# Software-pipelining the input preparation and early quarters of the second feed-forward block, with fixed engine order over the whole stretch

A Trainium2 kernel in Tile, reviewed for correctness before it was run.

## The reference

~~~python
import math
import jax
import jax.numpy as jnp
from jax import lax
import numpy as np
D_MODEL = 1024
BATCH = 1
SEQ = 256
DEPTH = 1
CTX_LEN = 256
GRID_W = 64
N_HEADS = 8
HEAD_DIM = 64
D_ATTN = N_HEADS * 2 * HEAD_DIM
D_HYENA = D_MODEL
SHORT_CONV = 3
FILTER_EMB = 33
FILTER_ORDER = 64
DECAY_TARGET = 1e-2
FAST_DECAY_PCT = 0.3
SLOW_DECAY_PCT = 1.5
D_FF = 2816
ROPE_THETA = 10000.0
Q_BLOCK = 128
N_MOD = 9
N_PROJ = 3 * D_HYENA + 3 * D_ATTN + 2 * D_MODEL
SPLITS = (3 * D_HYENA, 3 * D_HYENA + D_ATTN, 3 * D_HYENA + 2 * D_ATTN, 3 * D_HYENA + 3 * D_ATTN)
EPS = 1e-6
kernel_name = 'hybrid_hyena_diffattn_macaron_dit_layer'
def rmsnorm(x, g):
    xf = x.astype(jnp.float32)
    y = xf * lax.rsqrt(jnp.mean(xf * xf, axis=-1, keepdims=True) + EPS)
    return (y * g.astype(jnp.float32)).astype(x.dtype)
def modulate(x, shift, scale):
    return x * (1.0 + scale) + shift
def swiglu(x, w_in, w_out):
    gate, up = jnp.split(x @ w_in, 2, axis=-1)
    return (jax.nn.silu(gate) * up) @ w_out
def ffn_half(s, shift, scale, gate, g_pre, g_post, w_in, w_out):
    h = swiglu(modulate(rmsnorm(s, g_pre), shift, scale), w_in, w_out)
    return s + 0.5 * gate * rmsnorm(h, g_post)
def short_conv(x, w, b):
    L = x.shape[1]
    pad = SHORT_CONV // 2
    xp = jnp.pad(x, ((0, 0), (pad, pad), (0, 0)))
    return sum(xp[:, j:j + L] * w[j] for j in range(SHORT_CONV)) + b
def hyena_kernel(L, w1, b1, w2, b2, w3, b3, w4, freq):
    f32 = jnp.float32
    bands = (FILTER_EMB - 1) // 2
    t = jnp.linspace(0.0, 1.0, L, dtype=f32)[:, None]
    w = 2.0 * math.pi * jnp.arange(L, dtype=f32)[:, None] / L
    f = jnp.linspace(1e-4, bands - 1, bands, dtype=f32)[None, :]
    z = jnp.concatenate([t, jnp.cos(f * w), -jnp.sin(f * w)], axis=-1)
    h = jnp.sin(freq * (z @ w1 + b1))
    h = jnp.sin(freq * (h @ w2 + b2))
    h = jnp.sin(freq * (h @ w3 + b3))
    h = (h @ w4).astype(f32)
    deltas = jnp.linspace(math.log(DECAY_TARGET) / SLOW_DECAY_PCT,
                          math.log(DECAY_TARGET) / FAST_DECAY_PCT, D_HYENA, dtype=f32)
    decay = jnp.exp(-t * jnp.abs(deltas))
    h_fwd, h_bwd = jnp.split(h, 2, axis=-1)
    h_fwd = h_fwd * decay
    h_bwd = h_bwd * decay
    k = jnp.concatenate([h_fwd, jnp.zeros_like(h_fwd[:1]), h_bwd[:0:-1]], axis=0)
    return k / (jnp.sum(jnp.abs(k), axis=0, keepdims=True) + EPS)
def bidir_long_conv(u, k):
    L = u.shape[1]
    uf = jnp.fft.rfft(u.astype(jnp.float32), n=2 * L, axis=1)
    kf = jnp.fft.rfft(k, n=2 * L, axis=0)
    y = jnp.fft.irfft(uf * kf[None], n=2 * L, axis=1)[:, :L]
    return y.astype(u.dtype)
def hyena_branch(z_hy, conv_w, conv_b, filt, hy_bias):
    z = short_conv(z_hy, conv_w, conv_b)
    x0, x1, v = jnp.split(z, 3, axis=-1)
    k = hyena_kernel(z.shape[1], *filt)
    u = v * x1
    y = bidir_long_conv(u, k) + u * hy_bias
    return y * x0
def axial_rope_tables(L):
    rows = L // GRID_W
    r, col = jnp.meshgrid(jnp.arange(rows), jnp.arange(GRID_W), indexing='ij')
    r = r.reshape(-1).astype(jnp.float32)
    col = col.reshape(-1).astype(jnp.float32)
    half = HEAD_DIM // 2
    inv = ROPE_THETA ** (-jnp.arange(0, half, 2, dtype=jnp.float32) / half)
    ang = jnp.stack([r[:, None] * inv, col[:, None] * inv], axis=1)
    return jnp.cos(ang), jnp.sin(ang)
def apply_axial_rope(x, cos, sin):
    B, L = x.shape[:2]
    xr = x.reshape(B, L, N_HEADS, 2, 2, 2, HEAD_DIM // 4)
    x0, x1 = xr[..., 0, :], xr[..., 1, :]
    c = cos[None, :, None, None]
    s = sin[None, :, None, None]
    out = jnp.stack([x0 * c - x1 * s, x0 * s + x1 * c], axis=-2)
    return out.reshape(x.shape).astype(x.dtype)
def diff_attention(q, k, v, lam):
    B, L = q.shape[:2]
    nb = L // Q_BLOCK
    qb = jnp.moveaxis(q.reshape(B, nb, Q_BLOCK, N_HEADS, 2, HEAD_DIM), 1, 0)
    def block(qblk):
        s = jnp.einsum('bqhmd,bkhmd->bhmqk', qblk, k).astype(jnp.float32) * (HEAD_DIM ** -0.5)
        p = jax.nn.softmax(s, axis=-1)
        p = p[:, :, 0] - lam * p[:, :, 1]
        return jnp.einsum('bhqk,bkhe->bqhe', p.astype(v.dtype), v)
    o = lax.map(block, qb)
    return jnp.moveaxis(o, 0, 1).reshape(B, L, N_HEADS, 2 * HEAD_DIM)
def context_kv(h, w_in):
    B, L = h.shape[:2]
    k, v = jnp.split(h @ w_in[:, SPLITS[1]:SPLITS[3]], 2, axis=-1)
    return k.reshape(B, L, N_HEADS, 2, HEAD_DIM), v.reshape(B, L, N_HEADS, 2 * HEAD_DIM)
def token_mixer(h, w_in, conv_w, conv_b, filt, hy_bias, lam, lam_init, subln_g,
                w_hy_out, w_da_out, w_o, rope, ctx_kv):
    B, L = h.shape[:2]
    z_hy, q, k, v, gates = jnp.split(h @ w_in, SPLITS, axis=-1)
    y_hy = hyena_branch(z_hy, conv_w, conv_b, filt, hy_bias) @ w_hy_out
    q = q.reshape(B, L, N_HEADS, 2, HEAD_DIM)
    k = k.reshape(B, L, N_HEADS, 2, HEAD_DIM)
    v = v.reshape(B, L, N_HEADS, 2 * HEAD_DIM)
    if rope is not None:
        q = apply_axial_rope(q, *rope)
        k = apply_axial_rope(k, *rope)
    if ctx_kv is not None:
        k = jnp.concatenate([k, ctx_kv[0]], axis=1)
        v = jnp.concatenate([v, ctx_kv[1]], axis=1)
    o = diff_attention(q, k, v, lam)
    o = rmsnorm(o, subln_g) * (1.0 - lam_init)
    y_da = o.reshape(B, L, D_ATTN) @ w_da_out
    g_hy, g_da = jnp.split(jax.nn.sigmoid(gates), 2, axis=-1)
    return (g_hy * y_hy + g_da * y_da) @ w_o
def setup_inputs(seed: int = 0) -> dict:
    key = jax.random.key(seed)
    ks = jax.random.split(key, 32)
    f32 = jnp.float32
    def nrm(k, shape, scale):
        return jax.random.normal(k, shape, f32) * scale
    return {
        'x': nrm(ks[0], (BATCH, SEQ, D_MODEL), 1.0),
        'c': nrm(ks[1], (BATCH, D_MODEL), 1.0),
        'ctx': nrm(ks[2], (BATCH, CTX_LEN, D_MODEL), 1.0),
        'c_ctx': nrm(ks[3], (D_MODEL,), 1.0),
        'w_ada': nrm(ks[4], (DEPTH, D_MODEL, N_MOD * D_MODEL), 0.5 * D_MODEL ** -0.5),
        'b_ada': nrm(ks[5], (DEPTH, N_MOD * D_MODEL), 0.01),
        'norm_g': 1.0 + nrm(ks[6], (DEPTH, 6, D_MODEL), 0.02),
        'w_ff_in': nrm(ks[7], (DEPTH, 2, D_MODEL, 2 * D_FF), D_MODEL ** -0.5),
        'w_ff_out': nrm(ks[8], (DEPTH, 2, D_FF, D_MODEL), D_FF ** -0.5),
        'w_in': nrm(ks[9], (DEPTH, D_MODEL, N_PROJ), D_MODEL ** -0.5),
        'hy_conv_w': nrm(ks[10], (DEPTH, SHORT_CONV, 3 * D_HYENA), SHORT_CONV ** -0.5),
        'hy_conv_b': nrm(ks[11], (DEPTH, 3 * D_HYENA), 0.01),
        'filt_w1': nrm(ks[12], (DEPTH, FILTER_EMB, FILTER_ORDER), FILTER_EMB ** -0.5),
        'filt_b1': nrm(ks[13], (DEPTH, FILTER_ORDER), 0.1),
        'filt_w2': nrm(ks[14], (DEPTH, FILTER_ORDER, FILTER_ORDER), FILTER_ORDER ** -0.5),
        'filt_b2': nrm(ks[15], (DEPTH, FILTER_ORDER), 0.1),
        'filt_w3': nrm(ks[16], (DEPTH, FILTER_ORDER, FILTER_ORDER), FILTER_ORDER ** -0.5),
        'filt_b3': nrm(ks[17], (DEPTH, FILTER_ORDER), 0.1),
        'filt_w4': nrm(ks[18], (DEPTH, FILTER_ORDER, 2 * D_HYENA), FILTER_ORDER ** -0.5),
        'filt_freq': 1.0 + nrm(ks[19], (DEPTH, FILTER_ORDER), 0.01),
        'hy_bias': nrm(ks[20], (DEPTH, D_HYENA), 0.1),
        'lambda_q1': nrm(ks[21], (DEPTH, HEAD_DIM), 0.1),
        'lambda_k1': nrm(ks[22], (DEPTH, HEAD_DIM), 0.1),
        'lambda_q2': nrm(ks[23], (DEPTH, HEAD_DIM), 0.1),
        'lambda_k2': nrm(ks[24], (DEPTH, HEAD_DIM), 0.1),
        'subln_g': 1.0 + nrm(ks[25], (DEPTH, 2 * HEAD_DIM), 0.02),
        'w_hy_out': nrm(ks[26], (DEPTH, D_HYENA, D_MODEL), D_HYENA ** -0.5),
        'w_da_out': nrm(ks[27], (DEPTH, D_ATTN, D_MODEL), D_ATTN ** -0.5),
        'w_o': nrm(ks[28], (DEPTH, D_MODEL, D_MODEL), D_MODEL ** -0.5),
    }
def reference(x, c, ctx, c_ctx, w_ada, b_ada, norm_g, w_ff_in, w_ff_out, w_in,
              hy_conv_w, hy_conv_b, filt_w1, filt_b1, filt_w2, filt_b2, filt_w3, filt_b3,
              filt_w4, filt_freq, hy_bias, lambda_q1, lambda_k1, lambda_q2, lambda_k2,
              subln_g, w_hy_out, w_da_out, w_o):
    rope = axial_rope_tables(x.shape[1])
    xs, cs = x, ctx
    for l in range(DEPTH):
        lam_init = 0.8 - 0.6 * math.exp(-0.3 * l)
        lam = (jnp.exp(jnp.sum(lambda_q1[l] * lambda_k1[l]).astype(jnp.float32))
               - jnp.exp(jnp.sum(lambda_q2[l] * lambda_k2[l]).astype(jnp.float32)) + lam_init)
        mod_x = jnp.split((jax.nn.silu(c) @ w_ada[l] + b_ada[l])[:, None, :], N_MOD, axis=-1)
        mod_c = jnp.split((jax.nn.silu(c_ctx) @ w_ada[l] + b_ada[l])[None, None, :], N_MOD, axis=-1)
        g = norm_g[l]
        filt = (filt_w1[l], filt_b1[l], filt_w2[l], filt_b2[l], filt_w3[l], filt_b3[l],
                filt_w4[l], filt_freq[l])
        mixer_params = (w_in[l], hy_conv_w[l], hy_conv_b[l], filt, hy_bias[l], lam, lam_init,
                        subln_g[l], w_hy_out[l], w_da_out[l], w_o[l])
        xs = ffn_half(xs, mod_x[0], mod_x[1], mod_x[2], g[0], g[1], w_ff_in[l, 0], w_ff_out[l, 0])
        cs = ffn_half(cs, mod_c[0], mod_c[1], mod_c[2], g[0], g[1], w_ff_in[l, 0], w_ff_out[l, 0])
        hx = modulate(rmsnorm(xs, g[2]), mod_x[3], mod_x[4])
        hc = modulate(rmsnorm(cs, g[2]), mod_c[3], mod_c[4])
        y = token_mixer(hx, *mixer_params, rope, context_kv(hc, w_in[l]))
        xs = xs + mod_x[5] * rmsnorm(y, g[3])
        if l < DEPTH - 1:
            yc = token_mixer(hc, *mixer_params, None, None)
            cs = cs + mod_c[5] * rmsnorm(yc, g[3])
            cs = ffn_half(cs, mod_c[6], mod_c[7], mod_c[8], g[4], g[5], w_ff_in[l, 1], w_ff_out[l, 1])
        xs = ffn_half(xs, mod_x[6], mod_x[7], mod_x[8], g[4], g[5], w_ff_in[l, 1], w_ff_out[l, 1])
    return xs
_drawn_inputs = setup_inputs
def setup_inputs(seed=0):
    import zlib
    import numpy as np
    out = dict(_drawn_inputs(seed))
    spreads = {}
    factors = {'b_ada': 3.279,
     'norm_g': 5.021,
     'hy_conv_b': 8.0,
     'filt_b1': 7.565,
     'filt_b2': 7.394,
     'filt_b3': 5.297,
     'filt_freq': 8.0,
     'lambda_q1': 8.0,
     'lambda_k1': 8.0,
     'lambda_q2': 3.217,
     'subln_g': 8.0}
    for name, (base, spread) in spreads.items():
        noise = np.random.default_rng([zlib.crc32(name.encode()), seed]).standard_normal(out[name].shape)
        drawn = base * np.exp(spread * noise) if base else spread * noise
        out[name] = jnp.asarray(drawn.astype(out[name].dtype))
    for name, factor in factors.items():
        out[name] = (out[name] * factor).astype(out[name].dtype)
    return out
~~~

## The kernel before

This version passed the check below.

Parts that the change does not touch are left out, as marked.

~~~python
import math
from contextlib import ExitStack
import numpy as np
import concourse.bass as bass
import concourse.tile as tile
from concourse import mybir
from concourse._compat import with_exitstack
F32 = mybir.dt.float32
F32R = mybir.dt.float32r
I32 = mybir.dt.int32
AF = mybir.ActivationFunctionType
ALU = mybir.AluOpType
AX = mybir.AxisListType
P = 128
D = 1024
KT = D // P
SEQ = 256
CTX = 256
T2 = SEQ + CTX
DFF = 2816
FT = DFF // P
NH = 8
EPS = 1e-6
GROUPS1 = [(0, 7), (7, 14), (14, 22)]
NE, NE2 = 3, 5
MAGIC = 12582912.0
# ... lines 27 to 29 left out
PI_BELOW = 3.1415925
NRAW, NG, NT = 4, 34, 13
WARM, WARM2, WARM3, WARM4 = 9, 2, 5, 5
NF, NF1 = 4, 2
ADA = [([0] * 3 + [2, 2, 1, 2], [1] * 8), ([3] * 5 + [4] * 2, [1] * 8), ([1] * 8, [0] * 8), ([1] * 2 + [0] * 6, [0] * 8)]
V_C, V_CC, V_NG, V_BA, V_CW, V_CB, V_HB, V_SG = 0, 8, 16, 64, 136, 208, 232, 240
V_LQ1, V_LK1, V_LQ2, V_LK2, V_FB, V_FF, V_MASK = 241, 242, 243, 244, 245, 248, 249
NV = 250
class InOrder:
    pin = True
    def __init__(self, tc, engine, always=False):
        self.tc, self.engine, self.always = tc, engine, always
    def __getattr__(self, name):
        op = getattr(self.engine, name)
        def issue(*args, **kwargs):
            r = op(*args, **kwargs)
            return self.tc.keep_in_program_order(r) if InOrder.pin or self.always else r
        return issue
@with_exitstack
def tile_layer(ctx: ExitStack, tc: tile.TileContext, A: dict, out: bass.AP):
    nc = tc.nc
    PSUM = bass.MemoryType.PSUM
    act, dve, pe = (InOrder(tc, e) for e in (nc.scalar, nc.vector, nc.tensor))
    dve_late, act_late = InOrder(tc, nc.vector, True), InOrder(tc, nc.scalar, True)
    const = ctx.enter_context(tc.tile_pool(name="const", bufs=1))
    wp = ctx.enter_context(tc.tile_pool(name="wp", bufs=3))
    gp = ctx.enter_context(tc.tile_pool(name="gp", bufs=1))
    pp = ctx.enter_context(tc.tile_pool(name="pp", bufs=8, space=PSUM))
    dram = ctx.enter_context(tc.tile_pool(name="dram", bufs=1, space=bass.MemoryType.DRAM))
    def ps(name):
        return pp.tile([P, 512], F32, tag="ps", name=name)
    def G(name, dt=F32):
        return gp.tile([P, 512], dt, tag="g", bufs=NG, name=name)
    def T(name, dt=F32):
        return gp.tile([P, 512], dt, tag="t", bufs=NT, name=name)
    def S(name, n, bufs=4):
        return gp.tile([P, n], F32, tag=f"s{n}", bufs=bufs, name=name)
# ... lines 67 to 74 left out
    vec = const.tile([P, NV], F32, name="vec")
    ident = const.tile([P, P], F32, name="ident")
    rn = const.tile([P, KT], F32, name="rn")
    sc = const.tile([P, 34], F32, name="sc")
    ch = const.tile([P, KT, 4], F32R, name="ch")
    c4 = const.tile([P, NF, 4], F32, name="c4")
    xs = const.tile([P, KT, SEQ], F32, name="xs")
    hh = const.tile([P, KT, T2], F32R, name="hh")
    hl = const.tile([P, KT, T2], F32R, name="hl")
    ones = const.tile([P, P], F32, name="ones")
    modall = const.tile([P, 2, 72], F32, name="modall")
    modx, modc = modall[:, 0, :], modall[:, 1, :]
    sel = const.tile([4, 2], F32, name="sel")
    lamc = const.tile([P, 2], F32, name="lamc")
    gsall = const.tile([P, 2, KT], F32, name="gsall")
    ssum = const.tile([P, 2 * NH], F32, name="ssum")
    ssq = const.tile([P, 184], F32, name="ssq")
    mhalf = const.tile([P, 8], F32, name="mhalf")
    rowdram = dram.tile([2, KT, P], F32, name="rowdram")
    kdram = dram.tile([P, 2, 4, 512], F32, name="kdram")
# ... lines 95 to 106 left out
    for h in range(NH):
        heads.append(("win", 24 + h))
        heads.append(("win", 32 + h))
        if h < 4:
            for d in (2 * h, 2 * h + 1):
                heads += [("win", 48 + d), ("whyo", d)]
        else:
            heads.append(("win", 56 + h - 4))
    for d in range(4, 8):
        heads += [("win", 56 + d), ("wdao", 0, d - 4)]
# ... lines 117 to 144 left out
    def prefetch(upto, raw_upto):
        while len(raws) < min(raw_upto, len(plan)):
            src = source(plan[len(raws)])
            raw = wp.tile([P, 1024], F32, tag="raw", bufs=NRAW, name="raw")
            n = src.shape[1] * src.shape[2]
            nc.sync.dma_start(raw[:, :n].rearrange("p (k n) -> p k n", k=src.shape[1]), src)
            raws.append((raw, n))
        while len(ready) < min(upto, len(plan)):
            raw, n = raws[len(ready)]
            pool, bufs = (wt[0], 2) if plan[len(ready)] in held else (wp, 3)
            wh = pool.tile([P, 1024], F32R, tag="wh", bufs=bufs, name="wh")
            wl = pool.tile([P, 1024], F32R, tag="wl", bufs=bufs, name="wl")
            split(raw[:, :n], wh[:, :n], wl[:, :n])
            ready.append((wh, wl))
    def W(*u, ahead=3):
        i = at[0]
# ... lines 161 to 164 left out
        return w
    side = []
    def pump(n=1):
        for _ in range(n):
            for g in list(side):
                try:
                    next(g)
                except StopIteration:
                    side.remove(g)
    def drain():
        while side:
            pump()
    def split(src, hi, lo):
        act.activation(hi, src, AF.Copy)
        dve.tensor_tensor(lo, src, hi.bitcast(F32), ALU.subtract)
    def mm3(o, ah, al, bh, bl, start, stop):
        pe.matmul(o, lhsT=ah, rhs=bh, start=start, stop=False)
        pe.matmul(o, lhsT=ah, rhs=bl, start=False, stop=False)
        pe.matmul(o, lhsT=al, rhs=bh, start=False, stop=stop)
    def quarter(q, outs, w, n, j0=0):
        for lo in range(2):
            for k in range(2):
                kk = 2 * q + k
                for j, o in enumerate(outs, j0):
                    c = slice((2 * j + k) * P, (2 * j + k + 1) * P)
                    if lo:
                        pe.matmul(o, lhsT=w[0][:, c], rhs=hl[:, kk, 0:n], start=False, stop=kk == KT - 1)
                    else:
                        pe.matmul(o, lhsT=w[0][:, c], rhs=hh[:, kk, 0:n], start=kk == 0, stop=False)
                        pe.matmul(o, lhsT=w[1][:, c], rhs=hh[:, kk, 0:n], start=False, stop=False)
    def project_pairs(o, w, pairs):
        n = len(pairs)
        for k in range(n):
            c = slice(k * P, (k + 1) * P)
            t = pairs[k].shape[1] // 2
            if k < n - 1:
                pe.matmul(o, lhsT=w[0][:, c], rhs=pairs[k], start=k == 0, stop=False)
            pe.matmul(o[:, :t], lhsT=w[1][:, c], rhs=pairs[k][:, :t], start=False, stop=False)
            if k == n - 1:
                pe.matmul(o, lhsT=w[0][:, c], rhs=pairs[k], start=False, stop=True)
    def both(o, dst):
        t = o.shape[1] // 2
# ... lines 207 to 272 left out
    def ffn_in(w, c, t0, t1):
        pg = []
        for g in range(2):
            o = ps("ffi")[:, :t1 - t0]
            project(o, W(w, c, g), tokens(t0, t1))
            pg.append(o)
            if g == 0:
                pump()
# ... lines 281 to 319 left out
    fp = s1.enter_context(tc.tile_pool(name="fp", bufs=1))
    cb2 = [fp.tile([P, D], F32, name=f"cb{r}") for r in range(2)]
# ... lines 322 to 347 left out
    def filters():
# ... lines 349 to 381 left out
        for cb in range(2):
            pd = []
            for tt in range(2):
                hf, hb = T("hf"), T("hb")
                for z, dst in ((0, hf), (1, hb)):
                    o = ps("fo")
                    r = slice(tt * P, (tt + 1) * P)
                    pe.matmul(o, lhsT=h3[:, r], rhs=w4[2 * z + cb][0], start=True, stop=False)
                    pe.matmul(o, lhsT=h3[:, r], rhs=w4[2 * z + cb][1], start=False, stop=True)
                    mk = vec[:, V_MASK:V_MASK + 1] if (z == 1 and tt == 0) else 1.0
                    dve.scalar_tensor_tensor(dst, o, mk, decay[2 * tt + cb], ALU.mult, ALU.mult)
                parts = []
                for op in (ALU.add, ALU.subtract):
# ... lines 395 to 397 left out
                    split(v, vh, vl)
                    parts.append((vh, vl))
                pd.append(parts)
                act.activation(hf, hf, AF.Abs)
                act.activation(hb, hb, AF.Abs)
# ... lines 403 to 449 left out
    def ada_quarter(q, k0=0):
        if k0 == 0 and q not in arow:
            arow[q] = ps("arow")
        for k in range(k0, KT):
            for i in range(2):
                pe.matmul(arow[q][0:4, :], lhsT=ch[:, k, :], rhs=araw[q, k][i], start=k == 0 and i == 0,
                          stop=k == KT - 1 and i == 1)
    def ada_raw(q, n):
        if q not in arow:
            arow[q] = ps("arow")
        for k in range(n):
            pe.matmul(arow[q][0:4, :], lhsT=c4[:, k, :], rhs=araw[q, k], start=k == 0, stop=False)
    def normed(q, rb):
        for k in (2 * q, 2 * q + 1):
# ... lines 464 to 466 left out
    def ada_cols(q):
# ... lines 468 to 480 left out
        for k in (k0, k0 + 1):
            for r in range(2):
                t = slice(r * SEQ, (r + 1) * SEQ)
                sh, gs = modall[:, r, k:k + 1], gsall[:, r, k:k + 1]
                if k == k0 and r == 1:
                    dve.tensor_scalar(hh[:, k, t], xr[k][:, t], gs, sh, ALU.mult, ALU.add)
                else:
# ... lines 488 to 493 left out
    arow[0] = ps("arow")
    pe.matmul(arow[0][0:4, :], lhsT=c4[:, 0, :], rhs=araw[0, 0], start=True, stop=False)
    y = rstd(acc, T2)
    for k in range(1, NF):
        pe.matmul(arow[0][0:4, :], lhsT=c4[:, k, :], rhs=araw[0, k], start=False, stop=False)
    ada_split(0, NF)
    bc = tok_bcast(y, 4)
# ... lines 501 to 531 left out
    for c in range(NE):
        acts.append(ffn_act(pg[2 * c:2 * c + 2], T2))
    InOrder.pin = False
    side.append(filters())
    def ada(i):
        w = fp.tile([P, D], F32, tag="adaw", bufs=2, name="adaw")
        nc.sync.dma_start(w, A["wadaT"][i])
        junk = fp.tile([P, D], F32, tag="junk", bufs=1, name="junk")
# ... lines 540 to 577 left out
    for gi, (f0, f1) in enumerate(GROUPS1[:2]):
        for c in range(max(f0, NE), f1):
            acts.append(ffn_in("wi1", c, 0, T2))
            some_ada(ADA[gi][0][c - f0])
        for d in range(KT):
# ... lines 583 to 595 left out
    for (t0, t1, mod, xat) in ((0, SEQ, modx, lambda d: xs[:, d, :]), (SEQ, T2, modc, cs.at)):
# ... lines 597 to 601 left out
        for c in range(f0, f1):
            acts.append(ffn_in("wi1", c, t0, t1))
            some_ada(ADA[gi][0][c - f0])
        for d in range(KT):
# ... lines 606 to 611 left out
        drain()
        side.append(boundary(t0, t1, xat, acc1, hg, gs, mod[:, 24:32],
                             lambda d, t0=t0, t1=t1: hsb.at(d, t0, t1), wait=2))
    some_ada(56)
# ... lines 616 to 622 left out
    mp = s2.enter_context(tc.tile_pool(name="mp", bufs=1))
    dfh = mp.tile([P, 4, P], F32R, name="dfh")
    dfl = mp.tile([P, 4, P], F32R, name="dfl")
    dh = mp.tile([P, 4, SEQ], F32R, name="dh")
    dl = mp.tile([P, 4, SEQ], F32R, name="dl")
# ... lines 628 to 644 left out
    def long_conv(cb):
# ... lines 646 to 649 left out
        for tt in range(2):
# ... lines 651 to 654 left out
            split(o, a, b)
            uhl.append((a, b))
        yield
        us, yf = {}, []
# ... lines 659 to 664 left out
        for c, s, op in ((0, 2, ALU.subtract), (2, 0, ALU.add), (1, 3, ALU.subtract), (3, 1, ALU.add)):
# ... lines 666 to 671 left out
            split(ta, a, b)
            yf.append((a, b))
            yield
            yield
# ... lines 676 to 689 left out
    for chn in range(KT):
# ... lines 691 to 694 left out
        pump()
    side.append(dft_consts())
    for chn in range(KT):
        conv(proj_tile(chn, 0, SEQ, "px0"), chn, z0s.at(chn))
# ... lines 699 to 708 left out
    for q in range(2):
        os_ = [ps("pva") for _ in range(4)]
        for k2 in range(4):
            wh, wl = W("winv", q, k2)
            for k in range(2):
                kk = 2 * k2 + k
                for tt in range(4):
                    mm3(os_[tt], hh[:, kk, tt * P:(tt + 1) * P], hl[:, kk, tt * P:(tt + 1) * P],
                        wh[:, k * 512:(k + 1) * 512], wl[:, k * 512:(k + 1) * 512], kk == 0, kk == KT - 1)
            if k2 == 0:
                drain()
                side.append(long_conv(q))
            else:
                pump(3)
        for tt in range(4):
            split(os_[tt], vh.at(2 * tt + q), vl.at(2 * tt + q))
    drain()
    s2.close()
    s3 = ExitStack()
    ap = s3.enter_context(tc.tile_pool(name="ap", bufs=2))
    rope = ap.tile([P, 2, SEQ], F32, tag="rope", bufs=1, name="rope")
    nc.sync.dma_start(rope, A["rope"])
    swap = [(i + 16) % 32 for i in range(32)]
    def rotate(o, dst):
        ra = T("ra")[:, :SEQ]
        dve.stream_shuffle(ra, o, swap)
        dve.tensor_tensor(ra, ra, rope[:, 1, :], ALU.mult)
        dve.tensor_tensor(dst, o, rope[:, 0, :], ALU.mult)
        dve.tensor_tensor(dst, dst, ra, ALU.add)
    odh, odl, osb = Arr("odh", NH, SEQ, F32R), Arr("odl", NH, SEQ, F32R), Arr("osb", NH, SEQ)
    thd, mhy = Arr("thd", KT, SEQ), Arr("mhy", KT, SEQ)
    def attend(h, qq, kk, kl):
        ps_, es, sms = [], [], []
        for qt in range(2):
            sm = S("sm", 6, 6)
            ss = [ps("sc") for _ in range(2)]
            for m in range(2):
                c0 = m * SEQ + qt * P
                pe.matmul(ss[m], lhsT=qq[:, c0:c0 + P], rhs=kk[m], start=True, stop=False)
            for m in range(2):
                r, c0 = slice(64 * m, 64 * m + 64), m * SEQ + qt * P
                pe.matmul(ss[m], lhsT=qq[r, c0:c0 + P], rhs=kl[r, :], start=False, stop=True)
            for m in range(2):
                s_ = ss[m]
                dve.tensor_reduce(sm[:, m:m + 1], s_, axis=AX.X, op=ALU.max, negate=True)
                e = T("e")
                act.activation(e, s_, AF.Exp, bias=sm[:, m:m + 1], accum_out=sm[:, 2 + m:3 + m])
                es.append(e)
            dve.reciprocal(sm[:, 4:6], sm[:, 2:4])
            e0, e1 = es[2 * qt:]
            dve.tensor_tensor(sm[:, 5:6], sm[:, 5:6], lamc[:, 1:2], ALU.mult)
            act.activation(e1, e1, AF.Copy, scale=sm[:, 5:6])
            dve.scalar_tensor_tensor(e0, e0, sm[:, 4:5], e1, ALU.mult, ALU.add)
            yield
        yield
        pts = [ps("pt"), ps("pt")]
        for kt in range(4):
            for qt in range(2):
                c0 = (kt % 2) * SEQ + qt * P
                pe.transpose(pts[kt // 2][:, c0:c0 + P], es[2 * qt][:, kt * P:(kt + 1) * P], ident)
        pt = []
        for i in range(2):
            pth = ap.tile([P, T2], F32R, name="pth")
            ptl = ap.tile([P, T2], F32R, name="ptl")
            split(pts[i], pth, ptl)
            pt.append((pth, ptl))
        yield
        o = ps("po")[:, :SEQ]
        for kt in range(4):
            pth, ptl = pt[kt // 2]
            k = kt % 2
            c0 = (h % 4) * P
            mm3(o, vh.at(2 * kt + h // 4, c0, c0 + P), vl.at(2 * kt + h // 4, c0, c0 + P),
                pth[:, k * SEQ:(k + 1) * SEQ], ptl[:, k * SEQ:(k + 1) * SEQ], kt == 0, kt == 3)
        osq = T("osq")[:, :SEQ]
        act.activation(osb.at(h), o, AF.Copy)
        act.activation(osq, o, AF.Square)
        yield
        dve.tensor_copy(ssum[:, 2 * h:2 * h + 2], tok_sums(osq, SEQ))
        if h % 4 != 3:
            return
        yb = S("oy", 8, 6)
        rsqrt_cols(yb, ssum[:, 2 * h - 6:2 * h + 2], 8, 1.0 / P)
        yield
        yield
        for i in range(4):
            hi = h - 3 + i
            bc = tok_bcast(yb[:, 2 * i:2 * i + 2], 2)
            dve.scalar_tensor_tensor(osb.at(hi), osb.at(hi), lamc[:, 0:1], bc, ALU.mult, ALU.mult)
            split(osb.at(hi), odh.at(hi), odl.at(hi))
    def later(n, g):
        for _ in range(n):
            yield
            yield
            yield
        yield from g
    def gate_hy(d):
        th = T("th")[:, :SEQ]
        act.activation(th, proj_tile(48 + d, 0, SEQ, "pgh"), AF.Tanh, scale=0.5)
        pump()
        o = ps("yhy")[:, :SEQ]
        project(o, W("whyo", d), arrs(yhh, yhl))
        dve.scalar_tensor_tensor(mhy.at(d), th, 1.0, o, ALU.add, ALU.mult)
        pump()
    def gate_da(d):
        act.activation(thd.at(d), proj_tile(56 + d, 0, SEQ, "pgd"), AF.Tanh, scale=0.5)
        pump()
    for h in range(NH):
        qk = T("qk")
        q, kr = qk[:, 0:SEQ], qk[:, SEQ:T2]
        rotate(proj_tile(24 + h, 0, SEQ, "pq"), q)
        qq = ap.tile([P, T2], F32R, name="qq")
        kk = [ap.tile([P, T2], F32R, name=f"kk{m}") for m in range(2)]
        rows = [slice(64 * m, 64 * m + 64) for m in range(2)]
        for m in range(2):
            c = slice(m * SEQ, (m + 1) * SEQ)
            act.activation(qq[rows[m], c], q[rows[m], :], AF.Copy, scale=0.125)
            dve.scalar_tensor_tensor(qq[rows[1 - m], c], q[rows[m], :], 0.125, qq[rows[m], c].bitcast(F32),
                                     ALU.mult, ALU.subtract)
        kp = proj_tile(32 + h, 0, T2, "pk")
        kl = ap.tile([P, T2], F32R, name="kl")
        rotate(kp[:, 0:SEQ], kr)
        kh = ap.tile([P, T2], F32R, tag="kh", bufs=1, name="kh")
        split(kp[:, SEQ:T2], kh[:, SEQ:T2], kl[:, SEQ:T2])
        split(kr, kh[:, 0:SEQ], kl[:, 0:SEQ])
        for m in range(2):
            for r in rows:
                nc.scalar.dma_start(kk[m][r, :].bitcast(F32), kh[rows[m], :].bitcast(F32))
        pump()
        if h < 4:
            for d in (2 * h, 2 * h + 1):
                gate_hy(d)
                if d == 2 * h:
                    side.append(later(3 if h == 0 else 0, attend(h, qq, kk, kl)))
        else:
            gate_da(h - 4)
            side.append(attend(h, qq, kk, kl))
    def da_out(half, i):
        w = W("wdao", half, i)
        o = ps("yda")
        for j in range(2):
            for k in range(4):
                c, kk = slice((4 * j + k) * P, (4 * j + k + 1) * P), 4 * half + k
                mm3(o[:, j * SEQ:(j + 1) * SEQ], w[0][:, c], w[1][:, c], odh.at(kk), odl.at(kk), k == 0, k == 3)
        for j in range(2):
            d = 2 * i + j
            g = T("mg")[:, :SEQ]
            dve.scalar_tensor_tensor(g, thd.at(d), 1.0, o[:, j * SEQ:(j + 1) * SEQ], ALU.add, ALU.mult)
            dve.tensor_tensor(mhy.at(d), g, mhy.at(d), ALU.add)
    for d in range(4, 8):
        gate_da(d)
        da_out(0, d - 4)
        pump()
    drain()
    gs6 = cols_pre(modx, 4, 6, S("gs6", 8, 6))
    mgb, hgb = [G("mgb") for _ in range(2)], [G("hgb") for _ in range(2)]
    xtok = [G("xtok") for _ in range(4)]
    TS = SEQ + 2
    def token_rows():
        for i in range(4):
            half, tt = i // 2, i % 2
            o = ps("xt")
            for j in range(4):
                pe.transpose(o[:, j * P:(j + 1) * P], xs[:, 4 * half + j, tt * P:(tt + 1) * P], ident)
            act.activation(xtok[i], o, AF.Copy)
            yield
    def factor_rows(i, col, rows):
        o = ps("rows")
        pe.transpose(o[0:KT, 0:P], col, ident)
        r = T("row")[0:KT, 0:P]
        act.activation(r, o[0:KT, 0:P], AF.Copy)
        nc.scalar.dma_start(rowdram[i], r)
        flat_row = rowdram[i].rearrange("k p -> (k p)")
        for half in range(2):
            nc.sync.dma_start(rows[half], flat_row[half * 512:(half + 1) * 512].partition_broadcast(P))
    factor_rows(0, cols_post(modx, 3, 5, 1.0), mgb)
    factor_rows(1, cols_post(modx, 5, 8, 0.5), hgb)
    side.append(token_rows())
    mgh, mgl = Arr("mgh", KT, SEQ, F32R), Arr("mgl", KT, SEQ, F32R)
    for i in range(4):
        da_out(1, i)
        for d in (2 * i, 2 * i + 1):
            act.activation(mgh.at(d), mhy.at(d), AF.Copy, scale=0.5)
            dve.scalar_tensor_tensor(mgl.at(d), mhy.at(d), 0.5, mgh.at(d).bitcast(F32), ALU.mult, ALU.subtract)
            pump()
    for i in range(2):
        sh = modx[:, 48:56]
        act.activation(hh[:, :, SEQ + i], sh, AF.Copy)
        dve.tensor_tensor(hl[:, :, SEQ + i], sh, hh[:, :, SEQ + i].bitcast(F32), ALU.subtract)
    drain()
    s3.close()
    wt.append(ctx.enter_context(tc.tile_pool(name="wt", bufs=1)))
    def token_units(os_, w, half, k2, tt, acts):
        wh, wl = w
        for k in range(2):
            ah, al = acts[2 * k2 + k]
            r, c = slice(tt * P, (tt + 1) * P), slice(k * 512, (k + 1) * 512)
            mm3(os_[half, tt], ah[:, r], al[:, r], wh[:, c], wl[:, c], 2 * k2 + k == 0, 2 * k2 + k == len(acts) - 1)
    def squares(o, s):
        act.activation(T("sq"), o, AF.Square, accum_out=s)
    def times_rows(o, rows):
        r = G("rowed")
        dve.tensor_tensor(r, o, rows, ALU.mult)
        return r
    def add_scaled(x_, r, y):
        dve.scalar_tensor_tensor(x_, r, y, x_, ALU.mult, ALU.add)
    InOrder.pin = True
    os_ = {}
    mg = arrs(mgh, mgl)
    ym, s0 = {}, {}
    for half in range(2):
        for tt in range(2):
            os_[half, tt] = ps("yo")
        if half == 1:
            break
        for k2 in range(4):
            w = W("wot", half, k2)
            for tt in range(2):
                token_units(os_, w, half, k2, tt, mg)
        for tt in range(2):
            squares(os_[0, tt], ssq[:, tt:tt + 1])
            ym[0, tt] = times_rows(os_[0, tt], mgb[0])
            s0[tt] = rsqrt_tok(ssq[:, tt:tt + 1], None, True)
    w2 = [W("wot", 1, k2, ahead=2 if k2 == 3 else 3) for k2 in range(4)]
    xT = [ps("xT") for _ in range(4)]
    for tt in range(2):
        for k2 in range(4):
            token_units(os_, w2[k2], 1, k2, tt, mg)
    def turn(tt, k):
        c0 = (k % 2) * SEQ + tt * P
        pe.transpose(xT[k // 2][:, c0:c0 + P], xtok[2 * (k // 4) + tt][:, (k % 4) * P:(k % 4 + 1) * P], ident)
    squares(os_[1, 0], ssq[:, 2:3])
    ym[1, 0] = times_rows(os_[1, 0], mgb[1])
    y3 = rsqrt_tok(s0[0], ssq[:, 2:3], False)
    for half in range(2):
        add_scaled(xtok[2 * half], ym[half, 0], y3)
    for half in range(2):
        squares(xtok[2 * half], ssq[:, 4 + 2 * half:5 + 2 * half])
    for k in range(KT):
        turn(0, k)
    prefetch(at[0] + 2, at[0] + 2)
    keep_warm(WARM4)
    squares(os_[1, 1], ssq[:, 3:4])
    y3 = rsqrt_tok(s0[1], ssq[:, 3:4], False)
    for c in (slice(0, 256), slice(256, 512)):
        add_scaled(xtok[1][:, c], ym[0, 1][:, c], y3)
    ym[1, 1] = times_rows(os_[1, 1], mgb[1])
    def next_input(k):
        o = xT[k // 2][:, (k % 2) * SEQ:(k % 2 + 1) * SEQ]
        act.activation(hh[:, k, 0:SEQ], o, AF.Copy, scale=gs6[:, k:k + 1])
        dve.scalar_tensor_tensor(hl[:, k, 0:SEQ], o, gs6[:, k:k + 1], hh[:, k, 0:SEQ].bitcast(F32),
                                 ALU.mult, ALU.subtract)
    xc = [G("xc") for _ in range(4)]
    xn = [G("xn", F32R) for _ in range(KT)]
    def renormed(k):
        m = T("mod")[:, :SEQ]
        dve.tensor_tensor(m, xc[k // 2][:, (k % 2) * SEQ:(k % 2 + 1) * SEQ], rb4, ALU.mult)
        act.activation(m, m, AF.Identity, bias=modx[:, 48 + k:49 + k], scale=gs6[:, k:k + 1])
        split(m, xn[k][:, :SEQ], xn[k][:, SEQ:])
    def ffn2_act(pg):
        cc = S("cc", 2)
        t = T("tgu")
        for g in range(2):
            dve.tensor_copy(cc[:, g:g + 1], pg[g][:, SEQ:SEQ + 1])
            dve.tensor_tensor(t[:, g * SEQ:(g + 1) * SEQ], pg[g][:, 0:SEQ], rb4, ALU.mult)
        sg = T("sg")[:, :SEQ]
        act.activation(sg, t[:, 0:SEQ], AF.Silu, bias=cc[:, 0:1])
        dve.scalar_tensor_tensor(sg, t[:, SEQ:T2], cc[:, 1:2], sg, ALU.add, ALU.mult)
        a = G("a", F32R)
        split(sg, a[:, :SEQ], a[:, SEQ:])
        return a[:, :SEQ], a[:, SEQ:]
    pg = []
    acts = []
    turn(1, 0)
    turn(1, 1)
    for q in range(4):
        next_input(2 * q)
        next_input(2 * q + 1)
        if q == 0:
            add_scaled(xtok[3], ym[1, 1], y3)
        for i in range(2):
            w = W("early2", q, i)
            if i == 0:
                act.activation(xc[q], xT[q], AF.Copy)
            if q == 0:
                pg.extend(ps("ffi")[:, :TS] for _ in range(2 * NE - 4 if i else 4))
            quarter(q, pg[4 * i:4 * i + 4], w, TS)
            if i == 0 and q < 3:
                turn(1, 2 * q + 2)
                turn(1, 2 * q + 3)
        InOrder.pin = False
        if q == 1:
            for i in (1, 3):
                squares(xtok[i], ssq[:, 4 + i:5 + i])
            s4, y4 = S("rs_y", 4, 6)[:, 0:2], S("rs_y", 4, 6)[:, 0:2]
            dve.tensor_tensor(s4, ssq[:, 4:6], ssq[:, 6:8], ALU.add)
            rsqrt_cols(y4, s4, 2, 1.0 / D)
    rb4 = T("rb4")[:, :SEQ]
    act.activation(rb4, tok_bcast(y4, 2), AF.Copy)
    for c in range(NE):
        acts.append(ffn2_act(pg[2 * c:2 * c + 2]))
    ho = {}
    def ffn2_in(c):
        pg = []
        if c >= NE2:
            for g in range(2):
                pg.append(ps("ffi"))
                project_pairs(pg[g], W("wi2", c, g), xn)
            t = T("tgu")
            sg = T("sg")[:, :SEQ]
            act.activation(sg, both(pg[0], t[:, :SEQ]), AF.Silu)
            dve.tensor_tensor(sg, both(pg[1], t[:, SEQ:]), sg, ALU.mult)
            a = G("a", F32R)
            split(sg, a[:, :SEQ], a[:, SEQ:])
            return a[:, :SEQ], a[:, SEQ:]
        for g in range(2):
            o = ps("ffi")[:, :TS]
            project(o, W("wi2", c, g), tokens(0, TS))
            pg.append(o)
            for k in range(4 * (c - NE) + 2 * g, 4 * (c - NE) + 2 * g + 2):
                renormed(k)
        return ffn2_act(pg)
    def ffn2_out(w, half, tt, f):
        for j in range(2):
            ah, al = acts[f + j]
            r, c = slice(tt * P, (tt + 1) * P), slice(j * 512, (j + 1) * 512)
            mm3(ho[half, tt], ah[:, r], al[:, r], w[0][:, c], w[1][:, c], f + j == 0, f + j == FT - 1)
    for c in range(NE, FT):
        acts.append(ffn2_in(c))
        if c % 2 == 1 and c < FT - 1:
            for half in range(2):
                w = W("wo2", half, c - 3)
                for tt in range(2):
                    if c == NE:
                        ho[half, tt] = ps("ho")
                    ffn2_out(w, half, tt, c - 3)
    InOrder.pin = True
    last = [[W("wo2", half, f) for half in range(2)] for f in (FT - 4, FT - 2)]
    hm = {}
    for half in range(2):
        ffn2_out(last[0][half], half, 0, FT - 4)
    ffn2_out(last[0][0], 0, 1, FT - 4)
    y5 = None
    def finish(tt, half, c0=0, c1=512):
        x_ = xtok[2 * half + tt][:, c0:c1]
        add_scaled(x_, hm[tt, half][:, c0:c1], y5)
        nc.sync.dma_start(out[tt * P:(tt + 1) * P, half * 512 + c0:half * 512 + c1], x_)
    for tt in range(2):
        for half in range(2):
            if tt == 1 and half == 1:
                ffn2_out(last[0][1], 1, 1, FT - 4)
            ffn2_out(last[1][half], half, tt, FT - 2)
            s = ssq[:, 8 + 2 * tt + half:9 + 2 * tt + half]
            squares(ho[half, tt], s)
            if half == 0:
                mh = rsqrt_tok(s, None, True)
            else:
                y5 = rsqrt_tok(mh, s, False)
            hm[tt, half] = times_rows(ho[half, tt], hgb[half])
        finish(tt, 0)
        if tt == 0:
            finish(0, 1)
    finish(1, 1, 0, 256)
    finish(1, 1, 256, 512)
def _tables():
    f8, f4 = np.float64, np.float32
    L = SEQ
    t = np.linspace(0.0, 1.0, L, dtype=f4)
    bands = 16
    w = (f4(2.0 * math.pi) * np.arange(L, dtype=f4) / f4(L))[:, None]
    f = np.linspace(1e-4, bands - 1, bands, dtype=f4)[None, :]
    fw = f * w
    z = np.concatenate([t[:, None], np.cos(fw), -np.sin(fw)], axis=-1).astype(f4)
    fz = np.zeros((64, L), f4)
    fz[:33] = z.T
    deltas = np.linspace(math.log(1e-2) / 1.5, math.log(1e-2) / 0.3, D, dtype=f4)
    decay = np.exp(-t[:, None] * np.abs(deltas)).astype(f4)
    decay = decay.reshape(P, 2, D)
    fz = np.concatenate([fz[:, 0::2], fz[:, 1::2]], axis=1)
    tt = np.arange(L)
    fq, half = 2 * np.arange(P) + 1, np.pi / (2 * L)
    ang = half * ((2 * np.arange(P)[:, None, None] + np.arange(2)[None, :, None]) * fq % (4 * L)).astype(f8)
    dft = np.concatenate([np.cos(ang), -np.sin(ang)], axis=1).reshape(P, 4 * P)
    ang = half * (np.stack([fq, 2 * L - fq], axis=1)[:, :, None] * tt % (4 * L)).astype(f8)
    idft = np.concatenate([np.cos(ang), -np.sin(ang)], axis=1) / L
    inv = f4(10000.0) ** (-np.arange(0, 32, 2, dtype=f4) / f4(32))
    r, col = np.meshgrid(np.arange(L // 64), np.arange(64), indexing="ij")
    pos = np.stack([r.reshape(-1), col.reshape(-1)]).astype(f4)
    a = (pos[:, None, :] * inv[None, :, None]).astype(f4).astype(f8)
    ct = np.broadcast_to(np.cos(a)[None, :, None], (2, 2, 2, 16, L)).reshape(P, L)
    sg = np.array([-1.0, 1.0])[None, None, :, None, None]
    stb = (np.broadcast_to(np.sin(a)[None, :, None], (2, 2, 2, 16, L)) * sg).reshape(P, L)
    rope = np.stack([ct, stb], axis=1)
    sel = np.array([[1, 0], [0, 1], [1, 0], [0, 1]])
    return {k: np.ascontiguousarray(v, dtype=f4) for k, v in dict(
        fz=fz, decay=decay, dft=dft, idft=idft, rope=rope, sel=sel, ident=np.eye(P)).items()}
def _pack(i):
    def cols(v):
        return np.asarray(v).reshape(-1, P).T
    def pad(v):
        v = np.asarray(v).reshape(-1)
        o = np.zeros((P, 1), v.dtype)
        o[:v.size, 0] = v
        return o
    a = {k: np.asarray(v) for k, v in i.items()}
    o = _tables()
    mask = np.ones((P, 1), np.float32)
    mask[0] = 0.0
    o["vec"] = np.concatenate([
        cols(a["c"]), cols(a["c_ctx"]), cols(a["norm_g"]), cols(a["b_ada"]), cols(a["hy_conv_w"]),
        cols(a["hy_conv_b"]), cols(a["hy_bias"]), cols(a["subln_g"]),
        pad(a["lambda_q1"]), pad(a["lambda_k1"]), pad(a["lambda_q2"]), pad(a["lambda_k2"]),
        pad(a["filt_b1"]), pad(a["filt_b2"]), pad(a["filt_b3"]), pad(a["filt_freq"]), mask], axis=1)
    assert o["vec"].shape == (P, NV)
    o["xc"] = np.concatenate([a["x"][0].T, a["ctx"][0].T], axis=1).reshape(KT, P, T2).transpose(1, 0, 2)
    wa = a["w_ada"][0]
    o["wada01"] = wa[:, :2 * D].reshape(KT, P, 2, 4, 256).transpose(3, 1, 0, 2, 4).reshape(4, P, KT, 512)
    o["wadaT"] = wa[:, 2 * D:].T.reshape(56, P, D)
    for n in range(2):
        o[f"wi{n + 1}"] = a["w_ff_in"][0, n].reshape(KT, P, 2, FT, P).transpose(3, 2, 1, 0, 4)
    o["wo1"] = a["w_ff_out"][0, 0].reshape(FT, P, KT, P).transpose(2, 1, 0, 3)
    o["wo2"] = a["w_ff_out"][0, 1].reshape(FT, P, 2, 512).transpose(2, 1, 0, 3)
    wi = a["w_in"][0]
    o["win"] = wi.reshape(KT, P, 64, P).transpose(2, 1, 0, 3)
    o["winv"] = wi[:, 5 * D:6 * D].reshape(KT, P, 2, 512).transpose(2, 1, 0, 3)
    o["wot"] = a["w_o"][0].reshape(KT, P, 2, 512).transpose(2, 1, 0, 3)
    o["whyo"] = a["w_hy_out"][0].reshape(KT, P, KT, P).transpose(2, 1, 0, 3)
    o["wdao"] = a["w_da_out"][0].reshape(2, 4, P, KT, P).transpose(0, 2, 3, 1, 4).reshape(2, P, 4 * KT, P)
    fw1 = np.zeros((64, 64), np.float32)
    fw1[:33] = a["filt_w1"][0]
    o["fzw"] = np.concatenate([o.pop("fz"), fw1, a["filt_w2"][0], a["filt_w3"][0]], axis=1)
    o["fw4"] = a["filt_w4"][0]
    return {k: np.ascontiguousarray(v) for k, v in o.items()}
def kernel(**inputs):
    import concourse.bacc as bacc
    from concourse.bass_utils import run_bass_kernel_spmd
    nc = bacc.Bacc("TRN2", target_bir_lowering=False, num_devices=1)
    packed = _pack(inputs)
    arrays, args = {}, {}
    for name, a in packed.items():
        arrays[f"in_{name}_dram"] = a
        args[name] = nc.dram_tensor(f"in_{name}_dram", a.shape, mybir.dt.from_np(a.dtype), kind="ExternalInput").ap()
    out = nc.dram_tensor("out_0_dram", (SEQ, D), F32, kind="ExternalOutput").ap()
    with tile.TileContext(nc) as tc:
        tile_layer(tc, args, out)
    r = run_bass_kernel_spmd(nc, [arrays], core_ids=[0])
    return np.asarray(r.results[0]["out_0_dram"])[None]
~~~

## The change

The change prepares the operands of the second feed-forward block one quarter ahead: the transposes `turn(1, k)` and the scaled splits `next_input(k)` for quarter q+1 are issued before the matmuls of quarter q, so that the PE does not wait for ACT and DVE at each quarter. Program order on the three engines is now kept through all four quarters, so that the scheduler does not disturb this pipeline. The token-major copies of `xs` are also emitted in one go before the second half of the attention output projection, instead of being pumped between its steps.

~~~diff
--- before.py
+++ after.py
@@ -882,9 +882,10 @@
         for half in range(2):
             nc.sync.dma_start(rows[half], flat_row[half * 512:(half + 1) * 512].partition_broadcast(P))
     factor_rows(0, cols_post(modx, 3, 5, 1.0), mgb)
     factor_rows(1, cols_post(modx, 5, 8, 0.5), hgb)
-    side.append(token_rows())
+    for _ in token_rows():
+        pass
     mgh, mgl = Arr("mgh", KT, SEQ, F32R), Arr("mgl", KT, SEQ, F32R)
     for i in range(4):
         da_out(1, i)
         for d in (2 * i, 2 * i + 1):
@@ -978,32 +979,34 @@
         split(sg, a[:, :SEQ], a[:, SEQ:])
         return a[:, :SEQ], a[:, SEQ:]
     pg = []
     acts = []
-    turn(1, 0)
-    turn(1, 1)
+    for k in range(4):
+        turn(1, k)
+    next_input(0)
+    next_input(1)
+    add_scaled(xtok[3], ym[1, 1], y3)
     for q in range(4):
-        next_input(2 * q)
-        next_input(2 * q + 1)
-        if q == 0:
-            add_scaled(xtok[3], ym[1, 1], y3)
+        if q < 3:
+            next_input(2 * q + 2)
+            next_input(2 * q + 3)
         for i in range(2):
             w = W("early2", q, i)
             if i == 0:
                 act.activation(xc[q], xT[q], AF.Copy)
             if q == 0:
                 pg.extend(ps("ffi")[:, :TS] for _ in range(2 * NE - 4 if i else 4))
             quarter(q, pg[4 * i:4 * i + 4], w, TS)
-            if i == 0 and q < 3:
-                turn(1, 2 * q + 2)
-                turn(1, 2 * q + 3)
-        InOrder.pin = False
+            if i == 0 and q < 2:
+                turn(1, 2 * q + 4)
+                turn(1, 2 * q + 5)
         if q == 1:
             for i in (1, 3):
                 squares(xtok[i], ssq[:, 4 + i:5 + i])
             s4, y4 = S("rs_y", 4, 6)[:, 0:2], S("rs_y", 4, 6)[:, 0:2]
             dve.tensor_tensor(s4, ssq[:, 4:6], ssq[:, 6:8], ALU.add)
             rsqrt_cols(y4, s4, 2, 1.0 / D)
+    InOrder.pin = False
     rb4 = T("rb4")[:, :SEQ]
     act.activation(rb4, tok_bcast(y4, 2), AF.Copy)
     for c in range(NE):
         acts.append(ffn2_act(pg[2 * c:2 * c + 2]))
~~~

## The check

The check is the build for the chip, then a run in the instruction-level simulator with its race detector on. The run must end, and the outputs must be finite and agree with the reference within bounds. The ways it can end:

A. it passes
B. a data race: two accesses to the same memory (SBUF, PSUM or DRAM) that nothing orders, a PSUM bank conflict among them
C. a semaphore race: a wait that different increments can meet, or an increment or clear that is not ordered with a wait and can change what the wait sees
D. deadlock or hang: instructions wait on each other for ever, whether the build finds the cycle, the simulator stops, or the run times out
E. NaN or inf turns up in an output or on the way
F. wrong values: finite, but they differ from the reference by more than the check allows
G. a read of memory that was never written or still holds another tile's data, or an access out of bounds
H. the build refuses the kernel: no space, an operand or instruction that the hardware rules do not allow, or a check of the builder such as low-precision accumulation
I. the chip stops the program with an error

## The review, before the run

**Data order of the new pipeline.** `next_input(k)` reads `xT[k // 2]`, which `turn(0, k)` and `turn(1, k)` fill.
- Turns 0 to 3 come before the loop, 4 and 5 in trip 0, 6 and 7 in trip 1.
- `next_input` 0 and 1 come before the loop, 2 and 3 in trip 0, 4 and 5 in trip 1, 6 and 7 in trip 2.
- Each read follows its write, and each `quarter(q, ...)` follows the `hh`/`hl` columns it uses.
- `add_scaled(xtok[3], ...)` precedes `turn(1, 4)`, the first turn to read `xtok[3]`. `xtok[1]` is finished before turns 0 to 3.
- Every copy `xc[q]` follows both turns of its bank. No value changes.

**`token_rows` emitted at once.** It uses four `ps` tiles in an unpinned region. `xs` is final after the preceding `drain()`, and the four `xtok` tiles were live over this stretch anyway. Safe.

**Races, shapes, numerics.** Tile derives the semaphores and the same-bank serialisation. No shape, dtype or arithmetic changes. Columns `SEQ` and `SEQ + 1` of `hh`/`hl` are still written before `s3.close()`.

**PSUM slots.** The pool has `bufs=8`, which is every bank: the Trainium skill's PSUM page gives eight per partition.
- When `quarter(0, pg[4:6], ...)` runs in trip 0, `pg[0:4]` hold four banks and `xT[1]`, `xT[2]`, `xT[3]` hold three.
- `pg[4]` takes the eighth, available once `xc[0]` has been copied from `xT[0]`.
- `pg[5]` would be a ninth, so its first matmul must wait until `xT[1]` is released.
- The last reader of `xT[1]` is `act.activation(xc[q], xT[q], AF.Copy)` at q = 1, later in the code than the matmul that waits for it.

This dependence was already in the old version. It was satisfiable there because `InOrder.pin = False` stood at the end of trip 0, so the ACT work of trip 1 was free to move.

**ACT order in trip 1, now pinned.** The order is `next_input(4)`, `next_input(5)`, the split emitted by `W("early2", 1, 0)`, then the copy `xc[1]`.
- The two `next_input` calls are fine. Turns 4 and 5 stand on the PE before the second quarter call of trip 0.
- The split is the doubtful place. Call the early units e, e+1, e+2 and so on. `W` runs with `ahead=3`. `W("early2", 0, 1)` therefore prepares up to e+3, and `W("early2", 1, 0)` prepares e+4.
- `wh` and `wl` in `wp` have three slots. e+2 and e+3 are ready and unused until trip 1, so e+4 needs the slot of e+1.
- e+1 is the weight of `quarter(0, pg[4:6], ...)` and is not released until all of that call's matmuls are done.

**The cycle.**
- The split of e+4 waits for the matmuls with e+1.
- The `pg[5]` matmul among them waits for the bank of `xT[1]`.
- That bank waits for `xc[1]`.
- `xc[1]` is held behind the split of e+4, because `act` is pinned.

The PE cannot go round either, because `pe` is pinned in both versions at this point. Nothing else frees a bank: `xT[2]` and `xT[3]` are read even later.

**What could break the cycle.** The body of `W` and the set `held` are not shown. If one of e+1 to e+4 were in `held`, it would take a slot in `wt` and e+4 might not need e+1. The visible uses suggest otherwise. The four `wot` units of half 1 plus e make exactly five tiles for 3 + 2 slots, which explains `ahead=2 if k2 == 3`. The later `prefetch(at[0] + 2, at[0] + 2)` fits the same counting.

**Least trusted place.** The moved `InOrder.pin = False`, together with `W("early2", q, i)` standing before the `xc[q]` copy. As a slot deadlock, this should be found when the kernel is built.

Chances: A 0.10, B 0.01, C 0.01, D 0.84, E 0.005, F 0.01, G 0.01, H 0.01, I 0.005.

Forecast: D

## The result

The version deadlocked.

~~~text
DeadlockException: Deadlock detected!
Tile ffi_8705 (needed by I-8708, InstMatmult from kernel.py::45) is waiting for a slot of tag 'ps' of pool 'pp' (bufs=8); all of that tag's slots are held by ffi_8668, ffi_8669, ffi_8670, ffi_8671, ffi_8704, xT_8545, xT_8546, xT_8547.
Tile wh_8724 (needed by I-8726, InstActivation from kernel.py::45) is waiting for a slot of tag 'wh' (without tag= or offset=, a tile's tag is its name) of pool 'wp' (bufs=3); all of that tag's slots are held by wh_8617, wh_8663, wh_8700.
Tile raw_8836 (needed by I-8837, InstDMACopy from kernel.py::150) is waiting for a slot of tag 'raw' (without tag= or offset=, a tile's tag is its name) of pool 'wp' (bufs=4); all of that tag's slots are held by raw_8722, raw_8755, raw_8787, raw_8818.
If the tiles on a line above must be live at the same time, raise bufs= for their tag or give some of them another tag.
  line 1155, in kernel: with tile.TileContext(nc) as tc:
~~~

## The repair

A later version passed the same check. Against the failing version:

~~~diff
--- before.py
+++ after.py
@@ -985,20 +985,21 @@
     next_input(0)
     next_input(1)
     add_scaled(xtok[3], ym[1, 1], y3)
     for q in range(4):
         if q < 3:
             next_input(2 * q + 2)
             next_input(2 * q + 3)
         for i in range(2):
             w = W("early2", q, i)
-            if i == 0:
-                act.activation(xc[q], xT[q], AF.Copy)
+            if i == 0 and q < 3:
+                for j in (0, 1) if q == 0 else (q + 1,):
+                    act.activation(xc[j], xT[j], AF.Copy)
             if q == 0:
                 pg.extend(ps("ffi")[:, :TS] for _ in range(2 * NE - 4 if i else 4))
             quarter(q, pg[4 * i:4 * i + 4], w, TS)
             if i == 0 and q < 2:
                 turn(1, 2 * q + 4)
                 turn(1, 2 * q + 5)
         if q == 1:
             for i in (1, 3):
                 squares(xtok[i], ssq[:, 4 + i:5 + i])
~~~

## Why

**The lines.** The fault comes from moving `InOrder.pin = False` from the end of trip `q == 0` to after the loop, while the copy `act.activation(xc[q], xT[q], AF.Copy)` stays behind `w = W("early2", q, i)`. ACT then has to run trip 1 exactly as written.

**The PSUM side.** Tag `ps` has eight slots. The message lists ffi_8668 to ffi_8671, which are the four `pg` tiles made in trip 0 with `i == 0`. It also lists ffi_8704, which is `pg[4]`, and three `xT` tiles. These three are `xT[1]` to `xT[3]`, because only `xT[0]` has been copied by then.

ffi_8705 is `pg[5]`. `quarter` issues two matmuls on `pg[4]` before the first on `pg[5]`, which agrees with I-8708 as the third number after the two tiles.

**The weight side.** wh_8663 is numbered just before ffi_8668, and wh_8700 just before ffi_8704. They were made by the two `W` calls of trip 0. wh_8617 is older, and its number fits the `prefetch(at[0] + 2, at[0] + 2)` before the loop. wh_8724 comes after I-8708 and belongs to `W("early2", 1, 0)`. By that count wh_8617 is the weight of `quarter(0, pg[4:6], ...)`, and the other two are for trip 1.

**The cycle, in code order.**
1. Trip 0, `i == 1`: I-8708 waits for a bank. The next one to come free is that of `xT[1]`. Its last reader is the copy into `xc[1]`, which stands later, in trip 1.
2. Trip 1, `i == 0`: the split's activation I-8726 waits for a `wh` slot. The first to come free is wh_8617, whose readers are the trip 0 matmuls. They stand earlier but are stuck at step 1.
3. Trip 1, next on ACT: the copy into `xc[1]` stands after I-8726 and is pinned behind it.

The PE cannot skip I-8708, since it is pinned too. The line about raw_8836 follows from this. Raw slots are freed by splits, and the splits that would free these four are that of I-8726 itself and later ones, which stand behind it.

In the version before, step 1 held as well. The pin was off in trip 1, so the copy could be placed ahead of the split.

**The repair.** At `q == 0`, `for j in (0, 1) if q == 0 else (q + 1,):` copies both `xT[0]` and `xT[1]` before `quarter(0, pg[4:6], ...)`. The data is there, because turns 0 to 3 of token tile 1 precede the loop. Two banks are then free for `pg[4]` and `pg[5]`: four `pg`, `xT[2]`, `xT[3]` and these two make eight. I-8708 no longer needs anything from trip 1, so the cycle is gone. That is a cure, and the later version passed with the pin still on through the loop.

Of the repair, only the early copy of `xT[1]` breaks the cycle. Copying `xT[2]` and `xT[3]` a trip early, with the bound `q < 3`, keeps the copies one trip ahead. By the slot count these two could have stayed in trips 2 and 3 (not run).

The loop over `token_rows()`, the earlier turns and the earlier `next_input` calls are unchanged in the passing version and are not the fault. Clearing the pin after trip 0 again, with the new order kept, should also break the cycle (not run).

**Not settled.** The body of `W` and the set `held` are among the lines left out, so the match of `wh` tiles to units rests on the tile numbers. Whether the moved pin alone fails with the old order of `next_input` was not run.

## On a chip

The build raises the exception, so no program from this version reaches a chip. The cycle is not a mere objection of the checker: the PE needs a PSUM bank that ACT frees only after an instruction waiting on that same PE work, and instructions emitted in this order with those waits could not finish. This rests on the code and the tool's message; the Trainium skill's page "Debugging Trainium Hangs" names unsatisfiable dependencies as a cause of kernel hangs.

## The review in hindsight

The review was right in letter and cause. The deciding step was to count the `ps` slots at trip 0, "`pg[5]` would be a ninth, so its first matmul must wait until `xT[1]` is released", and then to walk ACT's pinned order in trip 1 up to "The split is the doubtful place."

The message confirms the two slot waits; the order on ACT follows from the code. ffi_8705 waits behind five `ffi` tiles and three `xT` tiles. The refused `wh` tile is in pool `wp` with three slots, needed by an activation. Its expectation that the build would find the cycle held as well.

The review left one door open: "If one of e+1 to e+4 were in `held`, it would take a slot in `wt`". The message closes it for the split that matters, since wh_8724 and all three holders are in `wp`. The review also saw that the bank dependence was old and had been satisfiable because the pin came off after trip 0, which points at the right line. The raw line, which it did not predict, is a consequence and no miss.

## What to carry to other kernels

When a stretch of code is newly held in program order, list for each instruction in it the slots it must wait for, and find the last reader that frees each one. If that reader stands later on an in-order engine, check what lies in front of it on that engine, including instructions that a helper such as a weight prefetch emits. A wait on a later release can be harmless while the scheduler may reorder, and become a cycle once it may not. Issuing the freeing copy before the instruction that needs the slot removed this cycle without giving up the fixed order; elsewhere, check that everything the copy itself waits for also stands earlier, and that no other reader still holds the slot.
